# Broadcast of the first layer's inverse RMS of x to all partitions: one-row matmuls against the constant tile, with the scale moved into the root

A Trainium2 kernel in Tile, reviewed for correctness before it was run.

## The reference

~~~python
import jax, jax.numpy as jnp
from jax import lax
import numpy as np
D_MODEL = 1024
BATCH = 1
SEQ = 1024
DEPTH = 2
GRID_W = 64
CTX_LEN = 256
W_CONV = D_MODEL
W_LRU = D_MODEL
W_EVEN = W_CONV + W_LRU
N_LRU_HEADS = 8
LRU_HEAD_DIM = W_LRU // N_LRU_HEADS
CONV_WIDTH = 31
CONV_PAD = (15, 15)
SHORT_CONV_WIDTH = 4
SHORT_CONV_PAD = (2, 1)
LRU_C = 8.0
W_POOL = 2 * D_MODEL
POOL_WINDOWS = (2, 4, 8, 16)
N_POOL_GROUPS = len(POOL_WINDOWS)
POOL_GROUP_DIM = W_POOL // N_POOL_GROUPS
N_EVEN = (DEPTH + 1) // 2
N_ODD = DEPTH // 2
RMS_EPS = 1e-6
LN_EPS = 1e-5
kernel_name = "hybrid_conv_rglru_pool_prefix_dit"
def rmsnorm(x, g):
    xf = x.astype(jnp.float32)
    y = xf * lax.rsqrt(jnp.mean(xf * xf, axis=-1, keepdims=True) + RMS_EPS)
    return (y * g.astype(jnp.float32)).astype(x.dtype)
def layernorm(x, g, b):
    xf = x.astype(jnp.float32)
    mu = jnp.mean(xf, axis=-1, keepdims=True)
    var = jnp.mean(jnp.square(xf - mu), axis=-1, keepdims=True)
    y = (xf - mu) * lax.rsqrt(var + LN_EPS) * g.astype(jnp.float32) + b.astype(jnp.float32)
    return y.astype(x.dtype)
def modulate(h, shift, scale):
    return h * (1 + scale) + shift
def depthwise_conv(u, w, b, pad):
    y = lax.conv_general_dilated(
        u, w[:, None, :].astype(u.dtype), window_strides=(1,), padding=(pad,),
        dimension_numbers=("NWC", "WIO", "NWC"), feature_group_count=u.shape[-1])
    return y + b.astype(u.dtype)
def conformer_conv(va, vg, p):
    u = va * jax.nn.sigmoid(vg)
    u = depthwise_conv(u, p["conv_w"], p["conv_b"], CONV_PAD)
    return jax.nn.silu(layernorm(u, p["ln_g"], p["ln_b"]))
def lru_coeffs(u2, p):
    bn, n = u2.shape[0], u2.shape[1]
    uf = u2.astype(jnp.float32)
    uh = uf.reshape(bn, n, 2, N_LRU_HEADS, LRU_HEAD_DIM)
    gr = jnp.einsum("bnkhi,khij->bnkhj", uh, p["w_r"].astype(jnp.float32)).reshape(bn, n, 2, W_LRU)
    gi = jnp.einsum("bnkhi,khij->bnkhj", uh, p["w_i"].astype(jnp.float32)).reshape(bn, n, 2, W_LRU)
    r = jax.nn.sigmoid(gr + p["b_r"].astype(jnp.float32))
    i = jax.nn.sigmoid(gi + p["b_i"].astype(jnp.float32))
    log_a = -LRU_C * r * jax.nn.softplus(-p["lam"].astype(jnp.float32))
    a = jnp.exp(log_a)
    bx = jnp.sqrt(-jnp.expm1(2.0 * log_a)) * (i * uf)
    return a, bx
def lru_scan(a, bx, h0, with_outputs):
    def step(h, ab):
        at, bt = ab
        h = at * h + bt
        return h, (h if with_outputs else None)
    hT, hs = lax.scan(step, h0, (jnp.swapaxes(a, 0, 1), jnp.swapaxes(bx, 0, 1)))
    return hT, hs
def rglru_branch(xb, p, h0, with_outputs):
    u = depthwise_conv(xb, p["sconv_w"], p["sconv_b"], SHORT_CONV_PAD)
    u2 = jnp.stack([u, u[:, ::-1]], axis=2)
    a, bx = lru_coeffs(u2, p)
    hT, hs = lru_scan(a, bx, h0, with_outputs)
    if not with_outputs:
        return None, hT
    y = hs[:, :, 0] + hs[::-1, :, 1]
    return jnp.swapaxes(y, 0, 1).astype(xb.dtype), hT
def even_mixer(h, h0, p):
    z = h @ p["w_in"]
    va, vg, ga, xb, gb = jnp.split(
        z, [W_CONV, 2 * W_CONV, 3 * W_CONV, 3 * W_CONV + W_LRU], axis=-1)
    y_a = conformer_conv(va, vg, p) * jax.nn.silu(ga)
    y_b, hT = rglru_branch(xb, p, h0, True)
    y_b = y_b * jax.nn.silu(gb)
    return jnp.concatenate([y_a, y_b], axis=-1) @ p["w_out"], hT
def multiscale_pool(u):
    n = u.shape[1]
    uf = u.astype(jnp.float32)
    s = jnp.pad(jnp.cumsum(uf, axis=1), ((0, 0), (1, 0), (0, 0)))
    t = jnp.arange(n)
    parts = []
    for g, w in enumerate(POOL_WINDOWS):
        lo = jnp.clip(t - w // 2, 0, n)
        hi = jnp.clip(t + w // 2, 0, n)
        sg = s[:, :, g * POOL_GROUP_DIM:(g + 1) * POOL_GROUP_DIM]
        cnt = (hi - lo).astype(jnp.float32)[None, :, None]
        parts.append((sg[:, hi] - sg[:, lo]) / cnt)
    return (jnp.concatenate(parts, axis=-1) - uf).astype(u.dtype)
def odd_mixer(h, p, on_grid):
    bn, n = h.shape[0], h.shape[1]
    z = h @ p["w_in"]
    u, g = jnp.split(z, [W_POOL], axis=-1)
    if on_grid:
        rows = n // GRID_W
        d = multiscale_pool(u.reshape(bn * rows, GRID_W, W_POOL)).reshape(bn, n, W_POOL)
    else:
        d = multiscale_pool(u)
    d = d.reshape(bn, n, N_POOL_GROUPS, POOL_GROUP_DIM)
    y = jnp.einsum("bngi,gij->bngj", d, p["w_grp"]).reshape(bn, n, W_POOL) * p["scale"]
    return (y * jax.nn.silu(g)) @ p["w_out"]
def setup_inputs(seed: int = 0) -> dict:
    key = jax.random.key(seed)
    ks = jax.random.split(key, 32)
    f32 = jnp.float32
    def nrm(k, shape, s):
        return s * jax.random.normal(k, shape, f32)
    ua = jax.random.uniform(ks[20], (N_EVEN, 2, W_LRU), f32, 0.9, 0.999)
    pa = ua ** (1.0 / LRU_C)
    lam = jnp.log(pa) - jnp.log1p(-pa)
    return {
        "x": nrm(ks[0], (BATCH, SEQ, D_MODEL), 1.0),
        "c": nrm(ks[1], (BATCH, D_MODEL), 1.0),
        "ctx": nrm(ks[2], (BATCH, CTX_LEN, D_MODEL), 1.0),
        "c_ctx": nrm(ks[3], (D_MODEL,), 1.0),
        "norm_g": 1.0 + nrm(ks[4], (DEPTH, D_MODEL), 0.1),
        "mod_w": nrm(ks[5], (DEPTH, D_MODEL, 3 * D_MODEL), 0.5 * D_MODEL ** -0.5),
        "mod_b": nrm(ks[6], (DEPTH, 3 * D_MODEL), 0.02),
        "ev_w_in": nrm(ks[7], (N_EVEN, D_MODEL, 3 * W_CONV + 2 * W_LRU), D_MODEL ** -0.5),
        "ev_conv_w": nrm(ks[8], (N_EVEN, CONV_WIDTH, W_CONV), CONV_WIDTH ** -0.5),
        "ev_conv_b": nrm(ks[9], (N_EVEN, W_CONV), 0.02),
        "ev_ln_g": 1.0 + nrm(ks[10], (N_EVEN, W_CONV), 0.1),
        "ev_ln_b": nrm(ks[11], (N_EVEN, W_CONV), 0.02),
        "ev_sconv_w": nrm(ks[12], (N_EVEN, SHORT_CONV_WIDTH, W_LRU), SHORT_CONV_WIDTH ** -0.5),
        "ev_sconv_b": nrm(ks[13], (N_EVEN, W_LRU), 0.02),
        "ev_w_r": nrm(ks[14], (N_EVEN, 2, N_LRU_HEADS, LRU_HEAD_DIM, LRU_HEAD_DIM), LRU_HEAD_DIM ** -0.5),
        "ev_b_r": nrm(ks[15], (N_EVEN, 2, W_LRU), 0.02),
        "ev_w_i": nrm(ks[16], (N_EVEN, 2, N_LRU_HEADS, LRU_HEAD_DIM, LRU_HEAD_DIM), LRU_HEAD_DIM ** -0.5),
        "ev_b_i": nrm(ks[17], (N_EVEN, 2, W_LRU), 0.02),
        "ev_lam": lam,
        "ev_w_out": nrm(ks[18], (N_EVEN, W_EVEN, D_MODEL), W_EVEN ** -0.5),
        "od_w_in": nrm(ks[21], (N_ODD, D_MODEL, 2 * W_POOL), D_MODEL ** -0.5),
        "od_w_grp": nrm(ks[22], (N_ODD, N_POOL_GROUPS, POOL_GROUP_DIM, POOL_GROUP_DIM), POOL_GROUP_DIM ** -0.5),
        "od_scale": 1.0 + nrm(ks[23], (N_ODD, W_POOL), 0.1),
        "od_w_out": nrm(ks[24], (N_ODD, W_POOL, D_MODEL), W_POOL ** -0.5),
        "final_g": 1.0 + nrm(ks[25], (D_MODEL,), 0.1),
    }
def reference(x, c, ctx, c_ctx, norm_g, mod_w, mod_b,
              ev_w_in, ev_conv_w, ev_conv_b, ev_ln_g, ev_ln_b, ev_sconv_w, ev_sconv_b,
              ev_w_r, ev_b_r, ev_w_i, ev_b_i, ev_lam, ev_w_out,
              od_w_in, od_w_grp, od_scale, od_w_out, final_g):
    bn = x.shape[0]
    sc = jax.nn.silu(c)
    scc = jax.nn.silu(c_ctx)
    for l in range(DEPTH):
        ctx_out_needed = any(j % 2 == 0 for j in range(l + 1, DEPTH))
        shift, scale, gate = jnp.split(sc @ mod_w[l] + mod_b[l], 3, axis=-1)
        hx = modulate(rmsnorm(x, norm_g[l]), shift[:, None], scale[:, None])
        if ctx_out_needed or l % 2 == 0:
            shift_c, scale_c, gate_c = jnp.split(scc @ mod_w[l] + mod_b[l], 3, axis=-1)
            hc = modulate(rmsnorm(ctx, norm_g[l]), shift_c, scale_c)
        j = l // 2
        if l % 2 == 0:
            pe = {"w_in": ev_w_in[j], "conv_w": ev_conv_w[j], "conv_b": ev_conv_b[j],
                  "ln_g": ev_ln_g[j], "ln_b": ev_ln_b[j], "sconv_w": ev_sconv_w[j],
                  "sconv_b": ev_sconv_b[j], "w_r": ev_w_r[j], "b_r": ev_b_r[j],
                  "w_i": ev_w_i[j], "b_i": ev_b_i[j], "lam": ev_lam[j], "w_out": ev_w_out[j]}
            h0 = jnp.zeros((bn, 2, W_LRU), jnp.float32)
            if ctx_out_needed:
                out_c, h_ctx = even_mixer(hc, h0, pe)
            else:
                xb_c = hc @ pe["w_in"][:, 3 * W_CONV:3 * W_CONV + W_LRU]
                _, h_ctx = rglru_branch(xb_c, pe, h0, False)
            out_x, _ = even_mixer(hx, h_ctx, pe)
        else:
            po = {"w_in": od_w_in[j], "w_grp": od_w_grp[j], "scale": od_scale[j], "w_out": od_w_out[j]}
            if ctx_out_needed:
                out_c = odd_mixer(hc, po, False)
            out_x = odd_mixer(hx, po, True)
        x = x + gate[:, None] * out_x
        if ctx_out_needed:
            ctx = ctx + gate_c * out_c
    return rmsnorm(x, final_g)
_drawn_inputs = setup_inputs
def setup_inputs(seed=0):
    import zlib
    import numpy as np
    out = dict(_drawn_inputs(seed))
    spreads = {}
    factors = {'ctx': 9.584,
     'ev_conv_b': 8.0,
     'ev_ln_g': 6.256,
     'ev_ln_b': 32.485,
     'ev_b_r': 51.438,
     'ev_b_i': 25.016,
     'od_scale': 3.492}
    for name, (base, spread) in spreads.items():
        noise = np.random.default_rng([zlib.crc32(name.encode()), seed]).standard_normal(out[name].shape)
        drawn = base * np.exp(spread * noise) if base else spread * noise
        out[name] = __import__('jax').numpy.asarray(drawn.astype(out[name].dtype))
    for name, factor in factors.items():
        out[name] = (out[name] * factor).astype(out[name].dtype)
    return out
~~~

## The kernel before

This version passed the check below.

Parts that the change does not touch are left out, as marked.

~~~python
from contextlib import ExitStack
import numpy as np
import concourse.bass as bass
import concourse.tile as tile
from concourse import mybir
from concourse._compat import with_exitstack
F32 = mybir.dt.float32
F32R = mybir.dt.float32r
AF = mybir.ActivationFunctionType
ALU = mybir.AluOpType
PSUM = bass.MemoryType.PSUM
P = 128
S = 1024
C = 256
E = C + S
D = 1024
KT = D // P
H = 512
HALF = (slice(0, H), slice(H, S))
ROW = 64
GROUPS = (1, 3, 2, 0)
WINDOWS = tuple(2 << g for g in GROUPS)
PADW = 8
PW = ROW + 2 * PADW
NR = H // ROW
O_CONVW = 0
O_CONVB = O_CONVW + KT * 31
O_LNG = O_CONVB + KT
O_L4 = O_LNG + KT
O_SCW = O_L4 + KT
O_SCB = O_SCW + KT * 4
O_BR = O_SCB + KT
O_BI = O_BR + 2 * KT
O_LAM = O_BI + 2 * KT
O_NG = O_LAM + 2 * KT
O_MB = O_NG + 2 * KT
O_OS = O_MB + 2 * 3 * KT
O_FG = O_OS + 2 * KT
N_SM = O_FG + KT
BOPS = ("b11", "t1", "t2", "b21", "t3", "b22", "t4")
@with_exitstack
def body(ctx, tc, xT, ctxT, cc, ccol, modT, modW, win, gw, wout, wu, grp, wg, wo1, small, edge, ident, outT):
    nc = tc.nc
    mult, add, sub = ALU.mult, ALU.add, ALU.subtract
    base = ctx.enter_context(tc.tile_pool(name="base", bufs=1))
    dpool = ctx.enter_context(tc.tile_pool(name="dpool", bufs=16))
    xpool = ctx.enter_context(tc.tile_pool(name="xpool", bufs=KT))
    wpool = ctx.enter_context(tc.tile_pool(name="wpool", bufs=2))
    tpool = ctx.enter_context(tc.tile_pool(name="tpool", bufs=4))
    apool = ctx.enter_context(tc.tile_pool(name="apool", bufs=2))
    pm = ctx.enter_context(tc.tile_pool(name="pm", bufs=4, space=PSUM))
    pc = ctx.enter_context(tc.tile_pool(name="pc", bufs=1, space=PSUM))
    dram = ctx.enter_context(tc.tile_pool(name="dram", bufs=1, space=bass.MemoryType.DRAM))
    wfold = [dram.tile([4, P, KT, P], F32, tag=f"wfold{g}", name=f"wfold{g}") for g in range(4)]
    yb_raw = [dram.tile([P, S], F32, tag=f"yb_raw{j}", name=f"yb_raw{j}") for j in range(KT)]
    y_raw = [{n: dram.tile([P, 2 * S], F32, tag=f"y_{n}_{p}", name=f"y_{n}_{p}") for n in BOPS} for p in range(2)]
    x1_part = [dram.tile([P, S], F32, tag=f"x1_part{j}", name=f"x1_part{j}") for j in range(KT)]
    def dtile(name, dt=F32):
        return dpool.tile([P, S], dt, tag="d", name=name)
    def xtile(name, dt=F32):
        return xpool.tile([P, S], dt, tag="x", name=name)
    def ttile(name):
        return tpool.tile([P, H], F32, tag="t", name=name)
    def atile(name):
        return apool.tile([P, NR * PW], F32, tag="acc", name=name)
    def psum(name):
        return pm.tile([P, H], F32, tag="mm", name=name)
    def wide(name):
        return pc.tile([P, S], F32, tag="xb", name=name)
    def banks(name, n):
# ... lines 71 to 73 left out
        return [pc.tile([P, H], F32, tag=f"c{i}", name=f"{name}_{i}") for i in range(2)]
# ... lines 75 to 95 left out
                chain[0] = d
    pe = [None]
    def mm(*args, **kw):
        with ExitStack() as pctx:
            if pe[0] is not None:
                pctx.enter_context(tc.issue_after(pe[0].ins))
            m = nc.tensor.matmul(*args, **kw)
            if chained[0]:
                pe[0] = m
    def wload(src, name, eng, n=D, out=None):
        raw = wpool.tile([P, n], F32, tag="wr", name=f"wr_{name}")
        load(raw, src)
        if out is None:
            hi = wpool.tile([P, n], F32R, tag="wh", name=f"wh_{name}")
            lo = wpool.tile([P, n], F32R, tag="wl", name=f"wl_{name}")
        else:
            hi, lo = out(f"wh_{name}", F32R), out(f"wl_{name}", F32R)
        split(raw, hi, lo, eng)
        return hi, lo
    def mm3_steps(ps, w, xs, cols, ks=KT, mm=nc.tensor.matmul):
        hi, lo = w
        xh, xl = xs
        for k in range(ks):
            kc = slice(k * P, (k + 1) * P)
            mm(ps, hi[:, kc], xh[k][:, cols], start=(k == 0), stop=False)
            mm(ps, hi[:, kc], xl[k][:, cols], start=False, stop=False)
            mm(ps, lo[:, kc], xh[k][:, cols], start=False, stop=(k == ks - 1))
            yield
    def mm3(ps, w, xs, cols, ks=KT):
        for _ in mm3_steps(ps, w, xs, cols, ks):
            pass
    sm = base.tile([P, N_SM], F32, name="sm")
    eg = base.tile([P, 4 * 16], F32, name="eg")
    def col(o, n=1):
        return sm[:, o : o + n]
    ones = base.tile([P, P], F32, name="ones")
    nc.vector.memset(ones, 1.0 / D)
    ones_r = base.tile([P, P], F32R, name="ones_r")
    nc.vector.tensor_copy(out=ones_r, in_=ones)
    eps_r = base.tile([P, 1], F32, name="eps_r")
    nc.vector.memset(eps_r, 1e-6)
    eps_l = base.tile([P, 1], F32, name="eps_l")
    nc.vector.memset(eps_l, 1e-5)
    tiny = base.tile([P, 1], F32, name="tiny")
    nc.vector.memset(tiny, 1e-34)
    NL = 2 * KT
    lam = col(O_LAM, NL)
    chalf = base.tile([P, NL], F32, name="chalf")
    cneg = base.tile([P, NL], F32, name="cneg")
    sa = base.tile([P, NL], F32, name="sa")
    sb = base.tile([P, NL], F32, name="sb")
    sz = base.tile([P, NL], F32, name="sz")
    def decay_exp():
        act(sa, lam, AF.Abs)
        act(sa, sa, AF.Exp, scale=-1.0)
    def decay_rates():
        scaled = lambda o, x, c, op: on("pool", nc.gpsimd.tensor_scalar, out=o, in0=x, scalar1=c, scalar2=None, op0=op)
        scaled(sb, sa, 2.0, add)
        vec(nc.vector.reciprocal, out=sb, in_=sb)
        gp(out=sz, in0=sa, in1=sb, op=mult)
        gp(out=sb, in0=sz, in1=sz, op=mult)
        on("pool", nc.gpsimd.memset, sa, 1.0 / 17.0)
        for n in range(7, -1, -1):
            gp(out=sa, in0=sa, in1=sb, op=mult)
            scaled(sa, sa, 1.0 / (2 * n + 1), add)
        gp(out=sa, in0=sa, in1=sz, op=mult)
        on("pool", nc.gpsimd.tensor_scalar, out=sb, in0=lam, scalar1=-1.0, scalar2=0.0, op0=mult, op1=ALU.max)
        scaled(sa, sa, 2.0, mult)
        gp(out=sa, in0=sa, in1=sb, op=add)
        scaled(chalf, sa, 4.0, mult)
        scaled(cneg, sa, -8.0, mult)
    def rstd_cols(acc, name, idD, rpool, wn):
        n = acc.shape[-1]
        nt = n // P
        ps, root = banks(f"ms_{name}", wn)
        r = rpool.tile([P, H // P], F32, tag="rc", name=f"rc_{name}")[:, :nt]
        for c in range(nt):
            mm(ps[:, c : c + 1], acc[:, c * P : (c + 1) * P], ones[:, 0:1], start=True, stop=True)
        nc.scalar.activation(r, ps[:, :nt], AF.Sqrt, bias=eps_r)
        nc.vector.reciprocal(r, r)
        t = ttile(f"dg_{name}")[:, :n]
        nc.vector.tensor_tensor(out=t.rearrange("p (c t) -> p c t", t=P),
                                in0=idD.unsqueeze(1).to_broadcast([P, nt, P]),
                                in1=r.unsqueeze(2).to_broadcast([P, nt, P]), op=mult)
        mm(root[:, :n], ones, t, start=True, stop=True)
        return root[:, :n]
    m0 = base.tile([P, 2, 3 * KT], F32, name="m0")
    a0 = base.tile([P, 2, KT], F32, name="a0")
    m1 = base.tile([P, 1, 3 * KT], F32, name="m1")
    a1 = base.tile([P, 1, KT], F32, name="a1")
# ... lines 186 to 192 left out
    def mod_scale(t, a, l, k, eng=nc.vector):
        n = t.shape[1]
        eng.scalar_tensor_tensor(out=a[:, :, k], in0=t[:, :, KT + k], scalar=1.0,
                                       in1=col(O_NG + l * KT + k).to_broadcast([P, n]), op0=add, op1=mult)
    def load_c(i, t, part=slice(0, D)):
        nc.sync.dma_start(t, cc[i, part].partition_broadcast(P))
        nc.scalar.activation(t, t, AF.Silu)
    def fold(g, raw_tile, out_tile, g_tile, w_tile):
        gh, gl = [], []
        for i in range(2):
            raw = raw_tile(f"graw_{g}_{i}")
            load(raw, grp[g, i])
            th = g_tile(f"gh_{g}_{i}", F32R)
            tl = g_tile(f"gl_{g}_{i}", F32R)
            split(raw, th, tl, nc.vector)
            gh += [th[:, 0:H], th[:, H:D]]
            gl += [tl[:, 0:H], tl[:, H:D]]
        yield
        ws = [wload(wu[g, kp], f"wu_{g}_{kp}", nc.gpsimd, out=w_tile[kp]) for kp in range(KT // 2)]
        yield
        for kp in range(KT // 2):
            wh, wl = ws[kp]
            for s in range(2):
                ps = psum(f"fold_{g}_{kp}_{s}")
                for i in range(4):
                    kc = slice(i * 2 * P + s * P, i * 2 * P + (s + 1) * P)
                    mm(ps, wh[:, kc], gh[i], start=(i == 0), stop=False)
                    mm(ps, wh[:, kc], gl[i], start=False, stop=False)
                    mm(ps, wl[:, kc], gh[i], start=False, stop=(i == 3))
                o = out_tile(f"fo_{g}_{kp}_{s}")
                nc.scalar.copy(o, ps)
                nc.scalar.dma_start(wfold[g][:, :, 2 * kp + s, :].rearrange("m p c -> p m c"),
                                    o.rearrange("p (m c) -> p m c", c=P))
            yield
    EVAC = 1000
    ctpool = tc.alloc_tile_pool(name="ctpool", bufs=4)
    cpool = tc.alloc_tile_pool(name="cpool", bufs=1)
    def ctile(name, dt):
        return ctpool.tile([P, D], dt, tag="ct", name=name)
    cL = cpool.tile([P, D], F32, name="cL")
    with ExitStack() as sctx:
        fpool = sctx.enter_context(tc.tile_pool(name="fpool", bufs=5))
        gpool = sctx.enter_context(tc.tile_pool(name="gpool", bufs=7))
        spool = sctx.enter_context(tc.tile_pool(name="spool", bufs=1))
        A, V = Written(nc.scalar), Written(nc.vector)
        acc = [atile("ssq0"), atile("ssq1")]
        accc = spool.tile([P, C], F32, name="ssqc")
        ccv = spool.tile([P, KT, 2], F32, name="ccv")
        cpad = spool.tile([P, KT, 32], F32, name="cpad")
        V.memset(cpad, 0.0)
        sel = tpool.tile([P, H], F32R, tag="t", name="sel")
        V.memset(sel.bitcast(F32), 0.0)
        for i in range(4):
            V.memset(sel[32 * i : 32 * i + 1, i * P : (i + 1) * P].bitcast(F32), 1.0)
        A.activation(a1[:, 0, 0:1], eps_r, AF.Sqrt)
        warm = psum("warm")
        for i in range(11):
            mm(warm[:, :P], ones, ones, start=True, stop=True)
        raws, gs, ws = {}, {}, {}
        def g_load(n, part=slice(0, D)):
            if n not in gs:
                raws["g", n] = dtile(f"graw_{n}")
                gs[n] = [gpool.tile([P, D], F32R, tag="g", name=f"{v}_{n}") for v in ("gh", "gl")]
            load(raws["g", n][:, part], grp[n // 2, n % 2][:, part])
        def w_load(n, src=None):
            raws[n] = wpool.tile([P, D], F32, tag="wr", name=f"wr_{n}")
            load(raws[n], wu[n // 4, n % 4] if src is None else src)
        def w_tiles(n):
            if n not in ws:
                ws[n] = [wpool.tile([P, D], F32R, tag=v, name=f"{v}_{n}") for v in ("wh", "wl")]
            return ws[n]
        def cast(eng, n, part=slice(0, D)):
            hi = gs[n[1]][0] if isinstance(n, tuple) else w_tiles(n)[0]
            f = eng.copy if eng is A else lambda o, i: eng.tensor_copy(out=o, in_=i)
            f(hi[:, part], raws[n][:, part])
        def low(n, part=slice(0, D)):
            hi, lo = gs[n[1]] if isinstance(n, tuple) else ws[n]
            V.tensor_tensor(out=lo[:, part], in0=raws[n][:, part], in1=hi[:, part].bitcast(F32), op=sub)
        folds, outs = {}, {}
        def fold_mm(n, s, i, terms=(0, 1, 2)):
            if (n, s) not in folds:
                folds[n, s] = psum(f"fold_{n}_{s}")
            kc = slice(i * 2 * P + s * P, i * 2 * P + (s + 1) * P)
            (gh, gl), (wh, wl) = [[t[:, HALF[i % 2]] for t in gs[2 * (n // 4) + i // 2]], ws[n]]
            for t in terms:
                mm(folds[n, s], (wh, wh, wl)[t][:, kc], (gh, gl, gh)[t],
                   start=(i == 0 and t == 0), stop=(i == 3 and t == 2))
        def fold_all(n, s, a=0, b=4):
            for i in range(a, b):
                fold_mm(n, s, i)
        def fold_copy(n, s):
            if s == 0:
                outs[n] = fpool.tile([P, S], F32, tag="fo", name=f"fo_{n}").rearrange("p (m s c) -> p m s c", s=2, c=P)
            A.copy(outs[n][:, :, s, :], folds[n, s].rearrange("p (m c) -> p m c", c=P))
        def fold_store(n):
# ... lines 288 to 305 left out
        def mod_mm(b, qs):
# ... lines 307 to 310 left out
            for q in qs:
                for e in range(4 // n):
                    k = (q % 4) * 2 + e if n == 2 else q - 8
                    for i in range(4):
                        c = (4 * e + i) * w
                        mm(modr[b][32 * i : 32 * i + 32, :w], cpad[:, k], modraw[q][:, c : c + w],
                           start=(k == 0), stop=(k == KT - 1), skip_group_check=True)
        def mod_cols(b):
# ... lines 319 to 322 left out
            for j in range(2):
                ms = slice(j * KT + k0, j * KT + k0 + n)
                V.tensor_tensor(out=m0[:, :, ms], in0=t[:, n * j : n * (j + 1), 0:2].rearrange("p m c -> p c m"),
                                in1=col(O_MB + ms.start, n).unsqueeze(1).to_broadcast([P, 2, n]), op=add)
            V.scalar_tensor_tensor(out=a0[:, :, k0 : k0 + n], in0=m0[:, :, KT + k0 : KT + k0 + n], scalar=1.0,
                                   in1=col(O_NG + k0, n).unsqueeze(1).to_broadcast([P, 2, n]), op0=add, op1=mult)
        hh, hl = [None] * KT, [None] * KT
        def x_scale(k, hs=(0, 1)):
            for h in hs:
                v = xs[k][:, HALF[h]]
                V.scalar_tensor_tensor(out=v, in0=v, scalar=a0[:, 0, k : k + 1], in1=rx[h], op0=mult, op1=mult)
        def x_high(k, part=slice(0, D)):
            if hh[k] is None:
                hh[k], hl[k] = dtile(f"h0h_{k}", F32R), dtile(f"h0l_{k}", F32R)
            A.activation(hh[k][:, part], xs[k][:, part], AF.Identity, bias=m0[:, 0, k : k + 1])
        def x_low(k, part=slice(0, D)):
            V.scalar_tensor_tensor(out=hl[k][:, part], in0=xs[k][:, part], scalar=m0[:, 0, k : k + 1],
                                   in1=hh[k][:, part].bitcast(F32), op0=add, op1=sub)
# ... lines 341 to 376 left out
        low(2)
        x_square(2)
        x_add(2)
        fold_all(1, 0)
        x_square(3)
        x_add(3)
        fold_copy(1, 0)
        x_square(4)
        x_add(4)
        fold_all(1, 1)
        g_load(2)
        w_load(4)
        g_load(3)
        cast(A, 3)
        low(3)
        fold_copy(1, 1)
        x_square(5)
        x_add(5)
        fold_all(2, 0)
        fold_copy(2, 0)
        x_square(6)
        x_add(6)
        fold_all(2, 1)
        for q in range(4):
            mod_load(q)
        w_load(5)
        x_square(7)
        x_add(7)
        cast(A, ("g", 2))
        low(("g", 2))
        fold_copy(2, 1)
        cast(A, 4)
        low(4)
        fold_all(3, 0)
        ms = wide("ms_x")
        for q in range(2):
            for i in range(4):
                c = (2 * i + q) % 4 * P
                mm(ms[32 * i : 32 * i + 32, q * P : (q + 1) * P], ones[:, :32], acc[i // 2][:, c : c + P],
                   start=True, stop=True, skip_group_check=True)
        root = ttile("rt_x")[:, : 2 * P]
        A.activation(root, ms[:, : 2 * P], AF.Sqrt, bias=eps_r)
        V.reciprocal(root, root)
        fold_copy(3, 0)
        fold_all(3, 1)
        cast(A, ("g", 3))
        low(("g", 3))
        parts = tpool.tile([P, 2, 2 * P], F32R, tag="t", name="hl_x")
        V.tensor_copy(out=parts[:, 0], in_=root)
        V.tensor_tensor(out=parts[:, 1], in0=root, in1=parts[:, 0].bitcast(F32), op=sub)
        A.activation(cpad[:, :, 0:2], ccv, AF.Silu)
        fold_copy(3, 1)
        A.activation(a1[:, 0, 0:1], eps_r, AF.Sqrt)
        for q in range(4, 8):
            mod_load(q)
        fold_store(0)
        for q in range(8, 12):
            mod_load(q)
        w_load(6)
        for q in range(12, 16):
            mod_load(q)
        fold_all(4, 0)
        fold_copy(4, 0)
        rx = banks("rx", 0)
        for i in range(4):
            for t in range(2):
                mm(rx[i // 2][:, (i % 2) * 2 * P : (i % 2 + 1) * 2 * P], sel[:, i * P : (i + 1) * P], parts[:, t],
                   start=(t == 0), stop=(t == 1))
        cast(A, 5)
        low(5)
        mod_mm(0, range(4))
        mod_cols(0)
        x_scale(0)
        x_scale(1)
        x_high(0)
        fold_all(4, 1)
        fold_copy(4, 1)
        x_high(1)
        x_low(0)
        x_low(1)
        fold_all(5, 0, 0, 1)
        mod_mm(1, range(4, 8))
        mod_cols(1)
        x_scale(2)
        x_scale(3)
        fold_all(5, 0, 1, 4)
        fold_copy(5, 0)
        x_high(2)
        x_high(3)
        mod_mm(2, range(8, 12))
        x_low(2)
        x_low(3)
        fold_all(5, 1)
        cast(A, 6)
        low(6)
        fold_copy(5, 1)
        w_load(7)
        fold_store(1)
        w_load(8, win[3 * KT])
        fold_store(2)
        mod_mm(2, range(12, 14))
        fold_all(6, 0, 0, 2)
        mod_mm(2, range(14, 16))
        mod_cols(2)
        cast(A, 7)
        fold_all(6, 0, 2, 4)
        x_scale(4, (0,))
        x_high(4, HALF[0])
# ... lines 485 to 533 left out
        xb0 = wide("xb0")
        first = (x for h in range(2) for x in mm3_steps(xb0[:, HALF[h]], ws[8], (hh, hl), HALF[h], KT, mm))
        for _ in range(KT + 5):
            next(first)
        cps = psum("ms_c")[:, :C]
        mm(cps, ones, accc, start=True, stop=True)
        for _ in first:
            pass
        A.activation(csq[1, 3], cps, AF.Sqrt, bias=eps_r)
        V.reciprocal(accc, csq[1, 3])
        A.activation(cL, cL, AF.Silu)
# ... lines 545 to 555 left out
    def ctx_split():
        for i in range(2):
            th, tl = ctile(f"cth{i}", F32R), ctile(f"ctl{i}", F32R)
            for k in range(4):
                cs = slice(k * C, (k + 1) * C)
                vec(nc.vector.tensor_scalar, out=cx[i][:, cs], in0=cx[i][:, cs], scalar1=a0[:, 1, 4 * i + k : 4 * i + k + 1],
                    scalar2=m0[:, 1, 4 * i + k : 4 * i + k + 1], op0=mult, op1=add)
# ... lines 563 to 584 left out
    def mm3_fixed(ps, w, xs, cols):
        hi, lo = w
        xh, xl = xs
        for k in range(KT):
            kc = slice(k * P, (k + 1) * P)
            on("pe", nc.tensor.matmul, ps, hi[:, kc], xh[k][:, cols], start=(k == 0), stop=False)
            on("pe", nc.tensor.matmul, ps, hi[:, kc], xl[k][:, cols], start=False, stop=False)
# ... lines 592 to 596 left out
    def raw_load(src, name):
        raw = wpool.tile([P, D], F32, tag="wr", name=f"wr_{name}")
        nc.sync.dma_start(raw, src)
        return raw
    def raw_split(raw, name):
        hi = wpool.tile([P, D], F32R, tag="wh", name=f"wh_{name}")
        lo = wpool.tile([P, D], F32R, tag="wl", name=f"wl_{name}")
# ... lines 604 to 607 left out
    NT = 15
    wsum = base.tile([P, KT, NT], F32, name="wsum")
    taps = col(O_CONVW, KT * 31).rearrange("p (j k) -> p j k", k=31)
    nc.vector.tensor_tensor(out=wsum, in0=taps[:, :, 0 : 2 * NT : 2], in1=taps[:, :, 1 : 2 * NT : 2], op=add)
    edges = base.tile([P, KT], F32, name="edges")
    edge_junk = base.tile([P, 8], F32, name="edge_junk")
# ... lines 614 to 623 left out
    def conv(j):
        acc_, late = banks(f"conv{j}", 0)
        ue, uo = us[j][:, 0::2], us[j][:, 1::2]
        ub = uo if j >= NSPREAD else both_sum(j)
        bias, edge_ = col(O_CONVB + j), edges[:, j : j + 1]
        w = lambda k: col(O_CONVW + 31 * j + k)
        both = lambda n: wsum[:, j, n : n + 1] if n < NT else w(30)
# ... lines 631 to 648 left out
        yield
        vec(nc.vector.scalar_tensor_tensor, out=ue, in0=ue, scalar=bias, in1=late, op0=add, op1=add)
        yield
        vec(nc.vector.scalar_tensor_tensor, out=late[:, : H - 1], in0=ub[:, 1:], scalar=both(8), in1=late[:, 1:],
# ... lines 653 to 659 left out
        yield
        vec(nc.vector.scalar_tensor_tensor, out=uo, in0=uo, scalar=bias, in1=late, op0=add, op1=add)
        yield
        ended[0] = j + 1
    ended, summed, spread_ = [0], [1], [0]
    NSPREAD = 5
# ... lines 666 to 698 left out
    with ExitStack() as actx:
        upool = actx.enter_context(tc.tile_pool(name="upool", bufs=4, reuse_waits="tile"))
        lpool = actx.enter_context(tc.tile_pool(name="lpool", bufs=1))
        L = [lpool.tile([P, E], F32, tag=f"l{i}", name=f"l{i}") for i in range(6)]
        def utile(name, dt=F32):
            return upool.tile([P, E], dt, tag="u", name=name)
        def first_tap(j, src, dst):
            act(dst, src, AF.Identity, bias=col(O_SCB + j), scale=col(O_SCW + 4 * j + 2))
        def other_taps(j, src, dst, between=0):
            n = src.shape[-1]
# ... lines 709 to 713 left out
        def rec_tanh(st):
            j, uc, gates, roots = st
            for d in range(2):
                act(roots[d], gates[2 * d], AF.Tanh, scale=chalf[:, d * KT + j : d * KT + j + 1])
        def rec_exp(st):
            j, uc, gates, roots = st
            for d in range(2):
                act(gates[2 * d], gates[2 * d], AF.Exp, scale=cneg[:, d * KT + j : d * KT + j + 1])
        def rec_root(st):
            for d in range(2):
                act(st[3][d], st[3][d], AF.Sqrt, bias=tiny)
        def rec_input(st, d):
            iu = st[2][2 * d + 1]
# ... lines 727 to 730 left out
        def rec_scan(st, d):
            at, iu = st[2][2 * d : 2 * d + 2]
            vec(nc.vector.scalar_tensor_tensor, out=iu, in0=at, scalar=1.0, in1=iu, op0=add, op1=mult)
            if d == 0:
                ctx_, lat = slice(0, C), slice(C, E)
                first = iu[:, C - 1 : C]
            else:
                ctx_, lat = slice(C - 1, None, -1), slice(E - 1, C - 1, -1)
                first = iu[:, 0:1]
            vec(nc.vector.tensor_tensor_scan, out=iu[:, ctx_], data0=at[:, ctx_], data1=iu[:, ctx_],
# ... lines 741 to 747 left out
        def gate_steps(j, w, u2, gates):
            gwh, gwl = w
            uh, ul = u2
            for d in range(2):
                for gi, ob in ((0, O_BR), (1, O_BI)):
                    kc = slice((2 * gi + d) * P, (2 * gi + d + 1) * P)
                    t = gates[2 * d + gi]
                    for a, n in ((0, C), (C, H), (C + H, H)):
# ... lines 756 to 758 left out
                        on("pe", nc.tensor.matmul, ps[:, :n], gwl[:, kc], uh[:, a : a + n], start=False, stop=True)
                        act(t[:, a : a + n], ps[:, :n], AF.Sigmoid, bias=col(ob + d * KT + j))
                        yield
        xb = xb0
# ... lines 763 to 766 left out
        for j in range(KT):
# ... lines 768 to 789 left out
            if state is None:
                all_of(mm3_fixed(xc, w_xb0, (ch, cl), slice(0, C)))
                first_tap(0, xc, uc[:, :C])
                other_taps(0, xc, uc[:, :C])
# ... lines 794 to 801 left out
            gwh, gwl = [tpool.tile([P, H], F32R, tag="t", name=f"w{n}_gw{j}") for n in "hl"]
            raw = wpool.tile([P, H], F32, tag="wr", name=f"wr_gw{j}")
# ... lines 804 to 838 left out
            if not final:
                xc = psum(f"xbc{j + 1}")[:, :C]
                all_of(mm3_fixed(xc, wnext, (ch, cl), slice(0, C)))
                ucn = utile(f"uc{j + 1}")
                first_tap(j + 1, xc, ucn[:, :C])
# ... lines 844 to 906 left out
        hi = wpool.tile([P, D], F32R, tag="wh", name="wh_gb4")
        lo = wpool.tile([P, D], F32R, tag="wl", name="wl_gb4")
# ... lines 909 to 916 left out
    vpool = ctx.enter_context(tc.tile_pool(name="vpool", bufs=2, reuse_waits="tile"))
    d2pool = ctx.enter_context(tc.tile_pool(name="d2pool", bufs=16, reuse_waits="tile"))
    def d2tile(name, dt=F32):
        return d2pool.tile([P, S], dt, tag="d2", name=name)
    hpool = ctx.enter_context(tc.tile_pool(name="hpool", bufs=1))
    m1p = hpool.tile([P, 2 * KT, 2], F32, name="m1p")
    cH = hpool.tile([P, H], F32, name="cH")
    def vtile(name):
        return vpool.tile([P, H], F32, tag="v", name=name)
    KH = KT // 2
# ... lines 927 to 946 left out
    def wquad_steps(ops, src, name, ring, late=False):
        raw = []
        for i in range(2):
            r = wpool.tile([P, D], F32, tag="wr", name=f"wr_{name}_{i}")
# ... lines 951 to 977 left out
    def prod(ps, w, op, first, last):
        xh, xl = op
        for k in range(KH):
# ... lines 981 to 983 left out
            nc.tensor.matmul(ps, hi, xl[k], start=False, stop=False, skip_group_check=not first)
            mm = nc.tensor.matmul(ps, lo, xh[k], start=False, stop=(k == KH - 1),
                                  skip_group_check=not first)
        return mm
    def quad(w, name, ops, put, ahead=None):
        p1, p2, p3, p4, p5, p6, p7 = w
# ... lines 990 to 1015 left out
        return w
    def keep_part(parts, name, i, x):
        parts[i] = ttile(f"s{i}_{name}")
        nc.scalar.copy(parts[i], x)
    def wr_tile(name):
        return wpool.tile([P, D], F32, tag="wr", name=name)
# ... lines 1022 to 1052 left out
    def wob_evict(m, h):
        v = ttile(f"wo_{m}_{h}")
        act(v, wob_ps[m][h], AF.Identity, scale=m0[:, 0, 2 * KT + m : 2 * KT + m + 1])
        t = vtile(f"xp{m}_{h}")
        nc.sync.dma_start(t, xT[m][:, HALF[h]])
# ... lines 1058 to 1060 left out
    def mean_parts(acc_, name):
        hi, lo = [tpool.tile([P, H], F32R, tag="t", name=f"{n}_{name}") for n in ("mh", "ml")]
        cast(hi, acc_)
        vec(nc.vector.tensor_tensor, out=lo, in0=acc_, in1=hi.bitcast(F32), op=sub)
        return hi, lo
    def mean(ps, parts):
        for n, v in enumerate(parts):
            on("pe", nc.tensor.matmul, ps, ones_r, v, start=(n == 0), stop=(n == 1))
    def ln_mean(h, parts):
        lnmu[h], lnsq[h] = banks(f"mu{h}", h)
        mean(lnmu[h], parts)
    lsq = {}
    def ln_square(j, h):
# ... lines 1074 to 1084 left out
    lnrt, lnr = {}, {}
    def ln_root(h, parts):
        ps, lnr[h] = banks(f"ms_ln{h}", h)
        mean(ps, parts)
        lnrt[h] = ttile(f"sq_ln{h}")
        act(lnrt[h], ps, AF.Sqrt, bias=eps_l)
    def ln_scale(h):
        vec(nc.vector.reciprocal, out=lnr[h], in_=lnrt[h])
# ... lines 1093 to 1095 left out
    def ln_silu(j, h):
        v = us[j][:, HALF[h]]
        act(v, v, AF.Silu, bias=col(O_L4 + j), scale=col(O_LNG + j))
    wob_ps = {}
    for m in range(KT):
# ... lines 1101 to 1107 left out
        for h in range(2):
            all_of(steps[h])
            if (m, h) == (KT - 2, 0):
                while ended[0] < KT:
                    fill(1)
                ln_sums()
                for q, parts in enumerate([mean_parts(lnacc[q][:, :H], f"mu{q}") for q in range(2)]):
                    ln_mean(q, parts)
            elif m >= KT - 2:
                q = m - KT + 2
# ... lines 1118 to 1174 left out
    def ring_w(name):
# ... lines 1176 to 1178 left out
        return dtile(name, F32R) if tag == "d" else wpool.tile([P, D], F32R, tag=tag, name=name)
# ... lines 1180 to 1255 left out
    dsh = hpool.tile([P, KH], F32, name="dsh")
# ... lines 1257 to 1263 left out
    def ring_x(name):
        return xpool.tile([P, S], F32R, tag="x", name=name)
    first_ring = iter(["wh", "wl", "wh", "wl"])
    def ring_first(name):
        tag = next(first_ring, None)
        return dtile(name, F32R) if tag is None else wpool.tile([P, D], F32R, tag=tag, name=name)
# ... lines 1270 to 1272 left out
    def split_x(name, i, src, shift, eng):
# ... lines 1274 to 1276 left out
        else:
            nc.scalar.activation(hi[i], src, AF.Identity, bias=shift)
            nc.vector.scalar_tensor_tensor(out=lo[i], in0=src, scalar=shift, in1=hi[i].bitcast(F32), op0=add, op1=sub)
    def scaled(h, k):
# ... lines 1281 to 1338 left out
    NK = 2 * KT
# ... lines 1340 to 1374 left out
    def wo_ring(tags):
        def ring(name):
# ... lines 1377 to 1379 left out
            if tag == "x":
                return xpool.tile([P, S], F32R, tag="x", name=name)
            return wpool.tile([P, D], F32R, tag=tag, name=name)
# ... lines 1383 to 1388 left out
    for m in range(0, NK, 2):
        wv = wv0 if m == 0 else v_weights(m, ring_x)
        if m == 0:
            for i in range(4):
                vp = wpool.tile([P, D], F32, tag=("wh", "wl")[i % 2], name=f"vp{i}")[:, : NR * PW]
# ... lines 1394 to 1396 left out
                vps.append(vp)
        parts = {}
        def to_tokens(i, h, x, part):
            if part is None:
                nc.scalar.copy(token[i][h], rows(x))
            elif part == 0:
                keep_part(parts, f"v{m}", i, x)
            elif i == 1:
                nc.scalar.copy(token[i][h], rows(x))
                nc.vector.tensor_tensor(out=token[i][h], in0=token[i][h], in1=rows(parts[i]), op=add)
            else:
                nc.vector.tensor_tensor(out=token[i][h], in0=rows(x), in1=rows(parts[i]), op=add)
        def to_gate(i, h, x, part):
            v = ys[m + i][:, HALF[h]]
            if part == 0:
                keep_part(parts, f"g{m}", i, x)
                return
            if part == 1:
                if i == 1:
                    nc.scalar.copy(v, x)
                    x = v
                nc.vector.tensor_tensor(out=v, in0=x, in1=parts[i], op=add)
                x = v
            silu[0] = nc.scalar.activation(v, x, AF.Silu)
# ... lines 1421 to 1451 left out
    GAINED = ((0, 1, 2, 3), (1, 2, 3))
    def square_fin(m, h, cols, v):
# ... lines 1454 to 1457 left out
        if m in GAINED[h]:
            nc.scalar.activation(v, v, AF.Identity, scale=col(O_FG + m))
    def gated(k, v, x):
        return nc.vector.scalar_tensor_tensor(out=v, in0=x, scalar=m1[:, 0, 2 * KT + k : 2 * KT + k + 1],
# ... lines 1462 to 1467 left out
    for m in range(0, KT, 2):
        parts = {}
        def put(i, h, x, part):
            if part == 0:
                keep_part(parts, f"wo0_{m}", i, x)
                return
            xp_n[0] += 1
            t = (vtile, lambda name: atile(name)[:, :H])[xp_n[0] % 2](f"xp{m}_{i}_{h}")
            nc.sync.dma_start(t, x1_part[m + i][:, HALF[h]])
            if part == 1:
                if i == 1:
                    x = copied(f"wo0_{m}", x)
                s = x if i == 0 else parts[i]
                nc.vector.tensor_tensor(out=s, in0=x, in1=parts[i], op=add)
                x = s
            gated(m + i, t, x)
# ... lines 1484 to 1506 left out
    for m in range(0, KT - 4, 2):
        def put(i, h, x, part):
# ... lines 1509 to 1512 left out
            if part != 0:
                square_fin(m + i, h, slice(0, H), v)
        def ahead():
            if m == 0:
# ... lines 1517 to 1538 left out
    def last_half0(m, w, ahead=None):
# ... lines 1540 to 1543 left out
        with tc.high_priority(offset=EVAC):
            evac = nc.scalar.copy(b, a)
        mm = prod(d, p4, ops["t4"], True, True)
        with tc.high_priority(offset=EVAC):
            gated(m + 1, y0, d)
        nxt = None
        if ahead is not None:
            with tc.issue_after(evac.ins):
                nxt = ahead()
        with tc.issue_after(mm.ins):
            prod(b, p6, ops["t2"], False, False)
        with tc.high_priority(offset=EVAC):
            gated(m, x1_, b)
        mm = prod(a, p2, ops["b21"], False, True)
        with tc.high_priority(offset=EVAC):
            gated(m, x0, a)
            fin_add(HALF[0], square(m, HALF[0]))
        with tc.issue_after(mm.ins):
            mm = prod(b, p7, ops["t3"], False, True)
        with tc.high_priority(offset=EVAC):
            gated(m + 1, y0, b)
            fin_add(HALF[0], square(m + 1, HALF[0]))
            vec = gated(m + 1, y1, b)
        return nxt, mm, vec
    m = KT - 4
    wa = w
    wb, _, _ = last_half0(m, wa, ahead)
    _, tail["pe"], tail["dve"] = last_half0(m + 2, wb)
    t("act", nc.scalar.activation, dsh[:, 0:1], fin[0][:, 0:1], AF.Sqrt)
    fps = [*(banks(f"fin_ms{h}", h) for h in range(2)), [psum("fin_ms2")] * 2]
    whole, local = slice(0, H), (slice(0, H // 2), slice(H // 2, H))
    part = (slice(H, H + H // 2), slice(H + H // 2, S))
    c4, c6 = psum("qc_l"), [psum(f"qc_l{n}") for n in range(2)]
    def product(w, op, c, cols, start):
        xh, xl = ops[op]
        s = slice(cols.start - H, cols.stop - H)
        t("pe", prod, c, w, ([v[:, s] for v in xh], [v[:, s] for v in xl]), start, not start)
    def fifth(m, w, c, cols):
# ... lines 1582 to 1594 left out
    def root(n, nt):
        r = hpool.tile([P, nt], F32, tag=f"rf_{n}", name=f"rf_{n}")
        t("act", nc.scalar.activation, r, fps[n][0][:, :nt], AF.Sqrt, bias=eps_r)
        return r
    def spread(n, r):
# ... lines 1600 to 1645 left out
    sums(0, fin[0], 4, True, True)
    r0 = root(0, 4)
    s7 = [fifth(m + 2, wb, c6[0][:, : H // 2], part[0])]
    d0 = spread(0, r0)
# ... lines 1650 to 1669 left out
    sums(1, fin_part(0), 2, True, True)
    ra = root(1, 2)
    q6.append(gate(m + 2, part[1], c6[1][:, : H // 2]))
    rb = []
# ... lines 1674 to 1676 left out
    sums(2, q6[1], 2, False, True)
    va = rows_of(1, da, lambda: rb.append(root(2, 2)))
    for _ in out0:
        pass
# ... lines 1681 to 1688 left out
def layout(i):
# ... lines 1690 to 1735 left out
    edge = np.tile(edge.reshape(1, 64), (P, 1))
# ... lines 1737 to 1754 left out
def kernel(**inputs):
# ... lines 1756 to 1759 left out
    for name, a in arrays.items():
        args.append(nc.dram_tensor(name, a.shape, mybir.dt.from_np(a.dtype), kind="ExternalInput").ap())
    args.append(nc.dram_tensor("outT", (KT, P, S), F32, kind="ExternalOutput").ap())
# ... lines 1763 to 1768 left out
~~~

## The change

The inverse RMS of x sits in four 32-partition strips and has to be spread over all 128 partitions. Instead of building a selector tile `sel` with five memsets and multiplying over the full contraction, each spread now uses a single row, `ones_r[r]` against `parts[r, t]`. `ones_r` holds 1/D rather than 1, so the root is taken of (ms + eps)/D², which makes its reciprocal D times the wanted value. The product of the two is the same inverse RMS, with less Vector work at the start and one fewer tile of tag "t".

~~~diff
--- before.py
+++ after.py
@@ -133,8 +133,10 @@
     ones_r = base.tile([P, P], F32R, name="ones_r")
     nc.vector.tensor_copy(out=ones_r, in_=ones)
     eps_r = base.tile([P, 1], F32, name="eps_r")
     nc.vector.memset(eps_r, 1e-6)
+    eps_s = base.tile([P, 1], F32, name="eps_s")
+    nc.vector.memset(eps_s, 1e-6 / D ** 2)
     eps_l = base.tile([P, 1], F32, name="eps_l")
     nc.vector.memset(eps_l, 1e-5)
     tiny = base.tile([P, 1], F32, name="tiny")
     nc.vector.memset(tiny, 1e-34)
@@ -239,12 +241,8 @@
         accc = spool.tile([P, C], F32, name="ssqc")
         ccv = spool.tile([P, KT, 2], F32, name="ccv")
         cpad = spool.tile([P, KT, 32], F32, name="cpad")
         V.memset(cpad, 0.0)
-        sel = tpool.tile([P, H], F32R, tag="t", name="sel")
-        V.memset(sel.bitcast(F32), 0.0)
-        for i in range(4):
-            V.memset(sel[32 * i : 32 * i + 1, i * P : (i + 1) * P].bitcast(F32), 1.0)
         A.activation(a1[:, 0, 0:1], eps_r, AF.Sqrt)
         warm = psum("warm")
         for i in range(11):
             mm(warm[:, :P], ones, ones, start=True, stop=True)
@@ -414,9 +412,9 @@
                 c = (2 * i + q) % 4 * P
                 mm(ms[32 * i : 32 * i + 32, q * P : (q + 1) * P], ones[:, :32], acc[i // 2][:, c : c + P],
                    start=True, stop=True, skip_group_check=True)
         root = ttile("rt_x")[:, : 2 * P]
-        A.activation(root, ms[:, : 2 * P], AF.Sqrt, bias=eps_r)
+        A.activation(root, ms[:, : 2 * P], AF.Sqrt, bias=eps_s, scale=1.0 / D ** 2)
         V.reciprocal(root, root)
         fold_copy(3, 0)
         fold_all(3, 1)
         cast(A, ("g", 3))
@@ -439,9 +437,10 @@
         fold_copy(4, 0)
         rx = banks("rx", 0)
         for i in range(4):
             for t in range(2):
-                mm(rx[i // 2][:, (i % 2) * 2 * P : (i % 2 + 1) * 2 * P], sel[:, i * P : (i + 1) * P], parts[:, t],
+                r = slice(32 * i, 32 * i + 1)
+                mm(rx[i // 2][:, (i % 2) * 2 * P : (i % 2 + 1) * 2 * P], ones_r[r], parts[r, t],
                    start=(t == 0), stop=(t == 1))
         cast(A, 5)
         low(5)
         mod_mm(0, range(4))
~~~

## The check

The check is the build for the chip, then a run in the instruction-level simulator with its race detector on. The run must end, and the outputs must be finite and agree with the reference within bounds. The ways it can end:

A. it passes
B. a data race: two accesses to the same memory (SBUF, PSUM or DRAM) that nothing orders, a PSUM bank conflict among them
C. a semaphore race: a wait that different increments can meet, or an increment or clear that is not ordered with a wait and can change what the wait sees
D. deadlock or hang: instructions wait on each other for ever, whether the build finds the cycle, the simulator stops, or the run times out
E. NaN or inf turns up in an output or on the way
F. wrong values: finite, but they differ from the reference by more than the check allows
G. a read of memory that was never written or still holds another tile's data, or an access out of bounds
H. the build refuses the kernel: no space, an operand or instruction that the hardware rules do not allow, or a check of the builder such as low-precision accumulation
I. the chip stops the program with an error

## The review, before the run

**Numerics.** `ones` is 1/1024, so `ms` is the mean square. The new activation takes sqrt(ms/D² + 1e-6/D²) = sqrt(ms + 1e-6)/1024. Its bias is about 9.5e-13, a normal fp32 number. The reciprocal is 1024·rstd, and `ones_r` multiplies it by 1/1024. Every factor is a power of two, exact in F32R, so the hi/lo split in `parts` loses nothing new. `eps_r` still serves the other roots unchanged. Safe.

**Which row is read.** The `ms` matmuls write `ms[32 * i : 32 * i + 32, q * P : (q + 1) * P]` with 32 equal rows per strip. The old `sel` had its single row of 1.0 at row 32i of block i. The new `r = slice(32 * i, 32 * i + 1)` takes that row of `parts`. The order of columns into `rx` is unchanged.

**Shapes and dtypes.** `ones_r[r]` is [1, 128], `parts[r, t]` is [1, 256], and the output is [128, 256] in half a bank. Both operands are F32R and start on the same partition: 0, 32, 64 or 96. The Trainium skill's page "TensorE: Matmul & The Clock Gate" lists these as legal row-tile starts. The output starts at partition 0 and covers all 128, so F32R gets no column tile. The unchanged code already uses 96 as an output start.

**Uninitialised reads.** The four strips and two column blocks of `ms` fill [128, 256]. `root` and both halves of `parts` are written whole. `ones_r` is written by `nc.vector.tensor_copy(out=ones_r, in_=ones)` before this phase, and Tile orders that copy with the matmul. `eps_s` is memset before use.

**PSUM flags.** Per i, t=0 starts and t=1 stops. The start for i=1 clears the bits of bank `rx[0]`, but columns 0–255 are finished by then. The same holds for i=2, 3 in `rx[1]`. This is the old sequence.

**Least trusted place: row tiles sharing a bank.** The old matmuls used all 128 rows. The new ones sit on row tiles 0, 32, 64 and 96. Tiles i=0 and i=1 both write `rx[0]`, and i=2 and i=3 both write `rx[1]`, over all four quadrants, back to back.

The skill's page "PSUM — Partial Sum Buffer" says that writes from different row tiles into one bank and quadrant collide when they overlap in time; 256 columns is far above the four from which it reports an error. `mm` adds only an issue order through `tc.issue_after`, which is not a completion wait.

Against that, `rx[0]` is one tile, and Tile tracks same-bank pairs within a tensor. The same skill material says matmuls start and complete in program order. A simulator that runs the PE queue in order sees no unordered pair. If the race detector models row-tile concurrency and Tile adds no wait, this is the first failure. Giving each row tile its own bank would remove the doubt.

**SBUF space.** `eps_s` adds one padded [P, 1] slot, about 32 bytes per partition. Removing `sel` frees nothing, because tag "t" keeps its four slots. A count of the visible pools in the late phase (base, dpool, xpool, wpool, tpool, apool, vpool, d2pool, hpool) gives about 212.5 thousand bytes against about 212,800. It is tight, and hidden tiles could matter, but 32 bytes probably fit.

**Slots and order.** One fewer tile of tag "t" only loosens the rotation. Five Vector instructions leave the chain, and no wait on them remains in the visible code. No other visible line names `sel`. The new name `r` replaces nothing visible at this scope; other uses are locals of functions.

**Semaphores.** All are generated by Tile, and no explicit counts change.

A 59%, B 20%, C 1%, D 2%, E 1%, F 4%, G 1%, H 11%, I 1%.

Forecast: A.

## The result

The version failed with a data race.

~~~text
PsumBankConflict: PSUM bank conflict (core 0): PE WRITE(rx_0_478) and the earlier PE WRITE(rx_0_478) both use PSUM bank 6, partitions 0-31, and nothing orders them: the earlier instruction is PE instruction #129 and engine PE is only synchronized with PE instructions through #108. PSUM collision: two Tensor Engine matmuls from different row tiles (stationary operands at SBUF partitions 0 and 32, tiling mode 32x128) write the same PSUM bank quadrant (partitions 0-127 and 0-127) without ordering. The PE array runs different row tiles of one tiling mode concurrently; on trn2 this is NRT error 1004 (PSUM_COLLISION) at 4 or more fp32 columns per matmul and silently wrong sums at 1-2 columns. Order the two with a semaphore wait, or put them on different banks. (neuron-cc's scheduler fences such pairs, in a pass concourse does not run; Tile serializes the accesses to each PSUM bank.)
Prior Instruction I-481 :  PE Matmult wait:S[DVE_49]>=37 out=[dt.float32@rx_0_478_set:[[512, 128], [1, 256]]] in=[dt.float32r@hl_x_430_set+256:[[512, 1], [1, 256]], dt.float32r@ones_r_119_set:[[128, 1], [1, 128]]] start_tensor_calc=False stop_tensor_calc=True tile_size=(32, 128) tile_position=(0, 0) 
Current Instruction I-482 :  PE Matmult out=[dt.float32@rx_0_478_set+256:[[512, 128], [1, 256]]] in=[dt.float32r@hl_x_430_set+16384:[[512, 1], [1, 256]], dt.float32r@ones_r_119_set+4096:[[128, 1], [1, 128]]] start_tensor_calc=True stop_tensor_calc=False tile_size=(32, 128) tile_position=(32, 0) 
~~~

## Why

**The fault.** These lines turn four full-array matmul pairs into pairs that each use one 32-row strip of the array:

`r = slice(32 * i, 32 * i + 1)`
`mm(rx[i // 2][:, (i % 2) * 2 * P : (i % 2 + 1) * 2 * P], ones_r[r], parts[r, t],`

Before the change both operands spanned 128 partitions, so every matmul used all the rows of the array. Now the contraction has one row. It starts at partition 0, 32, 64 or 96, so each `i` lands on its own row tile. The destination did not change: `rx[i // 2]` puts `i` = 0 and 1 in one bank, and 2 and 3 in the other.

**The pair in the message.** `parts` is [P, 2, 256], a row of 512 elements. I-481 reads `hl_x` at +256, which is row 0, `t` = 1, so `i` = 0. I-482 reads it at +16384 = 32 × 512, which is row 32, `t` = 0, so `i` = 1. The `ones_r` offset +4096 = 32 × 128 is again row 32, and the output offset +256 matches `i % 2` = 1. The two are consecutive, with tile positions (0, 0) and (32, 0) and tile size (32, 128).

Both write bank 6 on all four quadrants. Their columns differ, but the rule concerns the bank and quadrant, not the address. I-482 carries no wait. The earlier write is PE instruction #129, while PE is synchronized with PE only through #108. `mm` supplies an issue order through `tc.issue_after`, and that does not wait for completion.

The two terms of one `i` share a row tile, and the check did not stop at the pair for `i` = 0. By the same reading `i` = 2 and 3 conflict in `rx[1]`. The run stopped before showing that.

**What is unrelated.** `eps_s` and `scale=1.0 / D ** 2` are not part of the race. They only compensate for `ones_r` holding 1/D.

**Repair.** No repair is shown. The smallest one the evidence supports is to put back `sel`, its memsets and `sel[:, i * P : (i + 1) * P], parts[:, t]`. Those matmuls use the full array, and that form passed. This removes the concurrency itself, so it cures the fault. The root must go back to `bias=eps_r` with no scale: if `sel` holds 1.0 while the scale stays, the result is 1024 times too large. The reverted form is the version that passed; any variant that keeps part of the change is not run.

Another way is to let each bank be written from one row tile only, with 512 columns per strip. That changes the layout of `ms`, `root` and `parts` (not run). A completion wait between the tiles would also answer the message (not run).

**Not settled.** The message says that Tile serializes the accesses to each PSUM bank, yet no wait was emitted here. What is shown does not tell why. Whether the values would have been right is also unknown.

## On a chip

Yes, it can do harm on a chip: the Trainium skill's page "PSUM — Partial Sum Buffer" reports that two matmuls from different row tiles of one tiling mode into one bank and quadrant, when they overlap in time, raise error 1004 at four or more fp32 columns, and these write 256. The tool message says the same; this kernel itself was not run on a chip.

## The review in hindsight

The review named the cause exactly, under "Least trusted place: row tiles sharing a bank", but chose A and gave B 20%.

The step that went wrong is the inference from the first sentence to the second in "The same skill material says matmuls start and complete in program order. A simulator that runs the PE queue in order sees no unordered pair." Starting and ending in order does not exclude overlap. The skill's page "TensorE: Matmul & The Clock Gate" shows matmuls on different row tiles starting about 4 ns apart, while 256 columns at one per cycle of 2.4 GHz take about 107 ns.

The review also leaned on "Tile tracks same-bank pairs within a tensor" without finding a wait that came of it. The ordering that `mm` adds between these matmuls is `tc.issue_after`, which the review had itself called "not a completion wait".

"This is the old sequence" is right about the issue order and flags, but the operands went from 128 rows to one, as the review's next paragraph notes, so the old pass said nothing about concurrency. The words "columns 0–255 are finished by then" assumed the very ordering in doubt.

## What to carry to other kernels

When a change cuts a matmul's contraction below the full 128 rows, list the start partition of each stationary operand together with the bank and quadrants of its output. An issue-order edge is not such a wait, and a pass with full-array operands does not carry over.
